# A change to a kernel

A Trainium2 kernel in Tile for eight cores. Each change is traced through the code before it is run; then its result is given, and at the end why.

## The inputs

From the reference program:

~~~python
D_MODEL = 1024
BATCH = 1
SEQ = 256
DEPTH = 2
GRID_W = 64
CTX_LEN = 256
D_FF = 2816
FFN_RES = 0.5
N_MOD = 9
EPS = 1e-6
CONV_CH = 512
CONV_GROUPS = 8
CONV_WIDTH = 31
NA_HEADS = 8
NA_HEAD_DIM = 64
NA_WIDTH = NA_HEADS * NA_HEAD_DIM
NA_WIN_R = 8
NA_WIN_C = 16
EVEN_IN = 2 * CONV_CH + 3 * NA_WIDTH
MIX_WIDTH = CONV_CH + NA_WIDTH
SC_WIDTH = D_MODEL
SC_CONV = 3
N_EVEN = (DEPTH + 1) // 2
N_ODD = DEPTH // 2
kernel_name = "hybrid_conformer_natten_shortconv_dit"
_first_inputs = setup_float32
_narrow_inputs = setup_float32
~~~

The reference program's inputs, by name, type and shape, before any split over the cores:

~~~text
x: bfloat16 [1, 256, 1024]
c: bfloat16 [1, 1024]
ctx: bfloat16 [1, 256, 1024]
c_ctx: bfloat16 [1024]
w_mod: bfloat16 [2, 1024, 9216]
b_mod: bfloat16 [2, 9216]
norm_g: bfloat16 [2, 6, 1024]
ff1_w_gu: bfloat16 [2, 1024, 5632]
ff1_w_down: bfloat16 [2, 2816, 1024]
ff2_w_gu: bfloat16 [2, 1024, 5632]
ff2_w_down: bfloat16 [2, 2816, 1024]
ev_w_in: bfloat16 [1, 1024, 2560]
ev_w_out: bfloat16 [1, 1024, 1024]
ev_dw_w: bfloat16 [1, 31, 512]
ev_dw_b: bfloat16 [1, 512]
ev_ln_g: bfloat16 [1, 512]
ev_ln_b: bfloat16 [1, 512]
ev_rpb: bfloat16 [1, 8, 15, 31]
od_w_in: bfloat16 [1, 1024, 3072]
od_conv_w: bfloat16 [1, 3, 1024]
od_w_out: bfloat16 [1, 1024, 1024]
~~~

## The kernel

This version passes the check below. Parts that the changes do not touch are left out, as marked.

~~~python
import numpy as np
import ml_dtypes
from concourse import mybir
import concourse.bass as bass
RG = [list(range(8))]
BF = mybir.dt.bfloat16
F32 = mybir.dt.float32
I32 = mybir.dt.int32
ALU = mybir.AluOpType
ACTF = mybir.ActivationFunctionType
AX = mybir.AxisListType
EPS = 1e-6
ALL8 = ("core_a", "core_b", "hbm")
MAGIC = 1597374464.0
C2, C1, C0 = 0.38859636, -1.278046, 1.88943646
RK1, RK2 = C1 / C2, C0 / C2
MS = (128, 128, 96)
def input_shard_spec():
    return {
        "ff1_w_down": (None, ALL8, None),
        "ff2_w_down": (None, ALL8, None),
        "ev_dw_w": (None, None, ALL8),
        "ev_dw_b": (None, ALL8),
        "ev_ln_g": (None, ALL8),
        "ev_ln_b": (None, ALL8),
        "ev_rpb": (None, ALL8, None, None),
        "od_conv_w": (None, None, ALL8),
        "od_w_out": (None, ALL8, None),
    }
def _consts():
# ... lines 31 to 34 left out
    cen = np.tile(np.eye(64, dtype=np.float32) - 1.0 / 64.0, (2, 1))
# ... lines 36 to 50 left out
def kernel(tc, ins, outs):
# ... lines 52 to 55 left out
    with es:
        pool = es.enter_context(tc.sbuf_pool(name="sb", bufs=1))
        rot = es.enter_context(tc.sbuf_pool(name="rot", bufs=2))
        pp = es.enter_context(tc.psum_pool(name="pp", bufs=1))
        dram = es.enter_context(tc.tile_pool(name="dr", bufs=1, space=bass.MemoryType.DRAM))
        pid = nc.sync.partition_id()
        def load(out, in_):
            return nc.sync.dma_start(out=out, in_=in_)
        def mm(out, lhsT, rhs, start, stop):
            nc.tensor.matmul(out, lhsT, rhs, start=start, stop=stop)
        def TT(out, a, b, op):
            nc.vector.tensor_tensor(out, a, b, op=op)
        class Lazy:
            def __init__(self, *a, **k):
                self.a, self.t = (a, k), None
            def __getitem__(self, i):
                if self.t is None:
                    self.t = rot.tile(*self.a[0], **self.a[1])
                return self.t[i]
        DEP = mybir.DependencyInfo(mybir.DependencyClass.Sync, mybir.DependencyReason.DATA)
        todo = []
        ev_w = {}
        LAT = {"PE": 0.19, "DVE": 0.13, "ACT": 0.13, "DMA": 0.3, None: 0.0}
        eng_free = {e: 0.0 for e in LAT}
        slots = {"gu": [0.0] * 3, "dn": [0.0], "Y": [0.0], "S": [0.0], "M": [0.0]}
        procs = []
        cur = [None]
        class Ev:
            def __init__(self, t=None):
                self.t = t
            def set(self):
                self.t = cur[0].done
        class Proc:
            def __init__(self, gen, t, prio):
                self.gen, self.t, self.done, self.prio = gen, t, t, prio
                self.req = (None, 0.0, (), None, False)
        logs = []
        def log(k, what):
            logs.append((round(cur[0].done, 1), k, what))
        def spawn(gen, prio=0.0, t=None):
            procs.append(Proc(gen, t if t is not None else (cur[0].done if cur[0] else 0.0), prio))
        def use(eng, dur, evs=(), need=None, nb=False):
            return (eng, dur, evs, need, nb)
        def wait(*evs):
            return (None, 0.0, evs, None, False)
        def D(n, evs=(), nb=False):
            return ("DVE", 0.069 + 0.00104 * n, evs, None, nb)
        def A(n, evs=(), nb=False):
            return ("ACT", 0.06 + 0.00083 * n, evs, None, nb)
        def PEu(n, evs=(), need=None, nb=False):
            return ("PE", 0.059 * n, evs, need, nb)
        def rel(*names):
            for nm in names:
                slots[nm].append(cur[0].done)
        def run():
            while procs:
                best = None
                for p in procs:
                    eng, dur, evs, need, nb, boost = (p.req + (0.0,))[:6]
                    if any(e.t is None for e in evs) or (need and not slots[need]):
                        continue
                    st = max([p.t, eng_free[eng] if eng else 0.0] + [e.t for e in evs] + ([min(slots[need])] if need else []))
                    key = (st + (p.prio + boost if eng else -1.0), st)
                    if best is None or key < best[0]:
                        best = (key, st, p)
                if best is None or (best[2].prio >= 5 and todo and best[1] > max(q.t for q in procs) + 1.0):
                    assert todo, "planner: nothing can run"
                    issue()
                    continue
                if all(q.prio >= 5 for q in procs):
                    return
                _, st, p = best
                eng, dur, evs, need, nb = p.req[:5]
                if need:
                    slots[need].remove(min(slots[need]))
                if eng:
                    eng_free[eng] = st + dur
                p.done = st + dur + LAT[eng]
                p.t = st if nb else p.done
                cur[0] = p
                try:
                    p.req = next(p.gen)
                except StopIteration:
                    procs.remove(p)
                if eng == "DVE":
                    cur[0] = p
                    tick()
        sp_free = [3.6]
        def issue(ev=None):
            item = todo.pop(0)
            dur, fn = item if isinstance(item, tuple) else (0.05, item)
            ld = fn()
            now = cur[0].done if cur[0] else 0.0
            sp_free[0] = max(sp_free[0], now) + 0.46
            eng_free["DMA"] = max(eng_free["DMA"], sp_free[0] + 0.7) + dur
            if ev is not None:
                tc.add_manual_dep(ld.ins, ev.name, DEP, reason="pace")
            for e, left in list(ev_w.values()):
                if e.t is None and len(todo) <= left[0]:
                    e.t = eng_free["DMA"] + 0.4
        def pump(n, ev=None):
            for _ in range(n):
                if todo and ev is None:
                    issue()
        def tick():
            now = cur[0].done
            if not todo or not ev_w["W12"][0] or eng_free["DMA"] > now + 1.3 or sp_free[0] > now + 0.3:
                return
            for ins in reversed(nc.cur_bb.bb.instructions[-6:]):
                if ins.engine == mybir.EngineType.DVE:
                    issue(ins)
                    return
        def group(nm):
            ev_w[nm] = (Ev(), [len(todo)])
        def need(nm):
            return ev_w[nm][0]
        cvals = _consts().astype(ml_dtypes.bfloat16)
        cdram = nc.inline_tensor(cvals, name="ctab")
        ctab = pool.tile([128, cvals.shape[1] - 256], BF, name="ctab")
        ctb2 = pool.tile([128, 256], BF, name="ctb2")
        cc_row = pool.tile([16, 128], BF, name="cc_row")
        nc.scalar.dma_start(out=cc_row[0:8, :], in_=ins["c"][0, :].rearrange("(t f) -> t f", t=8))
        nc.scalar.dma_start(out=cc_row[8:16, :], in_=ins["c_ctx"][:].rearrange("(t f) -> t f", t=8))
        xt = {}
        tokt = Lazy([128, 2, 2, 1024], BF, name="tok", tag="sh1", bufs=1)
        for i, (nm, src) in enumerate((("x", x_in), ("c", ctx_in))):
            for a in range(2):
                xt[nm, a] = tokt[:, i, a, :]
        for a in range(2):
            nc.scalar.dma_start(out=xt["x", a], in_=x_in[0, a * 128:(a + 1) * 128, :])
        load(ctb2[:], cdram[:, 0:256])
        o = 0
        def cut(n):
            nonlocal o
            a = ctab[:, o:o + n]
            o += n
            return a
        anti, wmask, cen, o64, epsr = [cut(n) for n in (128, 256, 64, 64, 16)]
        ident, ones = ctb2[:, 0:128], ctb2[:, 128:256]
        def wm_tile(l, lo, n, nm, tag):
            t = Lazy([128, 8, n], BF, name=nm, tag=tag, bufs=1)
            b = pool.tile([1, n], BF, name=nm + "b")
            src = ins["w_mod"][l].rearrange("(k p) n -> p k n", p=128)
            def ld(ks):
                return (ks.stop - ks.start) * 128 * n * 2 / 330e3, lambda: load(t[:, ks, :], src[:, ks, bass.ds(pid * n + lo, n)])
            return (t, b), [lambda: load(b[:], ins["b_mod"][l:l + 1, bass.ds(pid * n + lo, n)])], ld
        wm0, ldb, ld = wm_tile(0, 0, 256, "wm0", "wma")
        ld(slice(0, 8))[1]()
        ldb[0]()
        def ffn_w(l, which):
            if (l, which) == (1, 2):
                gu = [Lazy([128, 8, 704], BF, name="gu12", tag="sh1", bufs=1)] * 2
            elif (l, which) == (0, 1):
                gu = [pool.tile([128, 4, 704], BF, name=f"gu01{kh}") for kh in range(2)]
            else:
                gu = [pool.tile([128, 8, 704], BF, name=f"gu{l}{which}")] * 2
            dn = pool.tile([128, 3, 1024], BF, name=f"dn{l}{which}") if (l, which) != (1, 2) else Lazy([128, 3, 1024], BF, name="dn12", tag="sh3", bufs=1)
            src = ins[f"ff{which}_w_gu"][l].rearrange("(k p) n -> p k n", p=128)
            two = gu[0] is not gu[1]
            def G(k, lo, n):
                return gu[k // 4][:, k % 4 if two else k, lo:lo + n]
            for kh in range(2):
                for g in range(2):
                    ks = slice(kh * 4, kh * 4 + 4)
                    kd = slice(0, 4) if two else ks
                    todo.append((1.09, lambda ks=ks, kd=kd, g=g, kh=kh: load(gu[kh][:, kd, g * 352:g * 352 + 352], src[:, ks, bass.ds(pid * 352 + g * 2816, 352)])))
            dsrc = ins[f"ff{which}_w_down"][l]
            for a in range(2):
                todo.append((0.8, lambda a=a: load(dn[:, a, :], dsrc[a * 128:(a + 1) * 128, :])))
            todo.append((0.58, lambda: load(dn[0:96, 2, :], dsrc[256:352, :])))
            return G, dn
        W01 = ffn_w(0, 1)
        gn = pool.tile([96, 128], BF, name="gn")
        load(gn[:], ins["norm_g"].rearrange("l j (t f) -> (l j t) f", f=128))
        pump(1)
        todo.append((0.41, lambda: load(ctab[:], cdram[:, 256:])))
        for a in range(2):
            todo.append((0.8, lambda a=a: load(xt["c", a], ctx_in[0, a * 128:(a + 1) * 128, :])))
        group("ctx")
        wm1, ldb, ld = wm_tile(0, 2048, 384, "wm1", "wma")
        todo += ldb + [ld(slice(4 * i, 4 * i + 4)) for i in range(2)]
        group("wm1")
        own = pool.tile([64, 1024], BF, name="own")
        for i, src in enumerate((x_in, ctx_in)):
            for h in range(2):
                todo.append((0.5, lambda i=i, h=h, src=src: load(own[i * 32 + h * 16:i * 32 + h * 16 + 16, :], src[0, bass.ds(pid * 16 + h * 128, 16), :])))
        group("own")
        small = pool.tile([22, 128], BF, name="small")
        nc.gpsimd.memset(small[:], 0.0)
        nc.gpsimd.dma_start(out=small[0:16, 0:64], in_=ins["ev_dw_w"][0, 0:16, :])
        nc.gpsimd.dma_start(out=small[0:15, 64:128], in_=ins["ev_dw_w"][0, 16:31, :])
        for i, nm in enumerate(("ev_dw_b", "ev_ln_g", "ev_ln_b")):
            nc.gpsimd.dma_start(out=small[16 + i:17 + i, 0:64], in_=ins[nm][:, :])
        nc.gpsimd.dma_start(out=small[19:22, :], in_=ins["od_conv_w"][0, :, :])
        tp = pool.tile([15, 128], BF, name="tp")
        nc.gpsimd.memset(tp[:], 0.0)
        nc.gpsimd.dma_start(out=tp[:, 48:79], in_=ins["ev_rpb"][0, 0, :, :])
        tpd = dram.tile([15, 128], BF, name="tpd")
        todo.append(lambda: load(tpd[:, :], tp[:]))
        evw = Lazy([128, 8, 5, 64], BF, name="evw", tag="sh3", bufs=1)
        esrc = ins["ev_w_in"][0].rearrange("(k p) n -> p k n", p=128)
        for j in range(5):
            todo.append((0.73, lambda j=j: load(evw[:, :, j, :], esrc[:, :, bass.ds(pid * 64 + 512 * j, 64)])))
        brev = [pool.tile([128, 4, 64], BF, name=f"brev{t}") for t in range(2)]
        for r in range(4):
            s = tpd[:, :]
            ap = bass.AP(s.tensor, s.offset + (7 - r) * 128, [[1, 64], [128, 4], [1, 64]])
            todo.append(lambda r=r, ap=ap: load(brev[r // 2][(r % 2) * 64:(r % 2) * 64 + 64, :, :], ap))
        evo = pool.tile([128, 1024], BF, name="evo")
        for j in range(2):
            todo.append(lambda j=j: load(evo[64 * j:64 * j + 64, :], ins["ev_w_out"][0, bass.ds(pid * 64 + 512 * j, 64), :]))
        n_early = len(todo)
        group("ev")
        W02 = ffn_w(0, 2)
        group("W02")
        wm1b, ldb, ld = wm_tile(0, 5120, 512, "wm1b", "wma")
        todo += ldb + [ld(slice(4 * i, 4 * i + 4)) for i in range(2)]
        group("wm1b")
        wm2, ldb, ld = wm_tile(1, 0, 1152, "wm2", "wmd")
        todo += ldb + [ld(slice(i, i + 1)) for i in range(8)]
        group("wm2")
        W11 = ffn_w(1, 1)
        group("W11")
        odw = Lazy([128, 8, 3, 128], BF, name="odw", tag="sh2", bufs=1)
        osrc = ins["od_w_in"][0].rearrange("(k p) n -> p k n", p=128)
        for j in range(3):
            for kh in range(2):
                todo.append((0.73, lambda j=j, kh=kh: load(odw[:, 4 * kh:4 * kh + 4, j, :], osrc[:, 4 * kh:4 * kh + 4, bass.ds(pid * 128 + 1024 * j, 128)])))
        odo = pool.tile([128, 1024], BF, name="odo")
        todo.append((0.8, lambda: load(odo[:], ins["od_w_out"][0, :, :])))
        group("od")
        W12 = ffn_w(1, 2)
        group("W12")
        for e, left in ev_w.values():
            left[0] = len(todo) - left[0]
        def bc_t(v):
            return v.unsqueeze(2).to_broadcast([128, 8, 16])
        def bc_k(r):
            return r.unsqueeze(1).to_broadcast([128, 8, 16])
        def t16(nm, dt=F32, bufs=3):
            return rot.tile([128, 8, 16], dt, name=nm, tag=nm, bufs=bufs)
        def g_rsqrt(src, n, res, parts=128, tag="rs", free=None):
            bufs = 1 if n > 16 else 4
            yield D(n)
            y0 = rot.tile([128, n], I32, name=tag + "y0", tag=tag + "y0", bufs=bufs)
            nc.vector.tensor_scalar(y0[0:parts], src.bitcast(I32), -0.5, MAGIC, op0=ALU.mult, op1=ALU.add)
            yf = y0[0:parts].bitcast(F32)
            t = rot.tile([128, n], F32, name=tag + "t", tag=tag + "t", bufs=bufs)
            yield D(n)
            TT(t[0:parts], yf, yf, ALU.mult)
            yield D(n)
            TT(t[0:parts], t[0:parts], src, ALU.mult)
            if free:
                rel(free)
            yield D(n)
            nc.vector.scalar_tensor_tensor(t[0:parts], t[0:parts], RK1, t[0:parts], op0=ALU.add, op1=ALU.mult)
            out = rot.tile([128, n], F32, name=tag + "o", tag=tag + "o", bufs=bufs)
            yield D(n)
            nc.vector.scalar_tensor_tensor(out[0:parts], t[0:parts], RK2, yf, op0=ALU.add, op1=ALU.mult)
            res.append(out)
        def g_xch(out, in_, pattern, stream, kind, ev=None, n=0, dma=0.73):
            with tc.collective(replica_groups=RG, shared_outs=[out], sems=1, stream=stream) as cc:
                (recv,) = cc.sems
                inc = cc.remote_dma_broadcast_einops(out, in_, remote_sem=recv, **{kind: pattern})
                cc.wait_inc(recv, inc, acquire=[out])
            t0 = cur[0].done
            eng_free["DMA"] = max(eng_free["DMA"], t0 + 0.4) + dma
            yield use(None, eng_free["DMA"] + LAT["DMA"] - t0)
            log(stream, "xch %s trig %.1f" % (kind, t0))
        def g_list(items, ev, res=None):
            for eng, dur, fn in items:
                yield use(eng, dur)
                x = fn()
                if res is not None:
                    res.append(x)
            ev.set()
        def g_mod(wm, n, nm, stream, res, npump, evs=()):
            t, b = wm
            nch = n // 128
            for j in range(nch):
                yield use("PE", 0.35, evs, need="M" if j == 0 else None, nb=True)
                if j == 0:
                    ps = pp.tile([128, nch, 2], F32, name="ps_" + nm, tag="M")
# ... lines 339 to 343 left out
            s = pool.tile([128, nch, 2], F32, name="s_" + nm)
            evi = nc.vector.tensor_copy(s[:], ps[:])
            rel("M")
            ev = pool.tile([128, 8, nch, 2], F32, name="e_" + nm)
            yield from g_xch(ev[:], s[:], "R p n c -> S p R n c", stream, "repeat", evi, npump, 0.1)
            res.append(ev[:].rearrange("p r n c -> p (r n) c").rearrange("p (k t) c -> p k t c", t=8))
        def svec(m1, g, nm):
            v = pool.tile([128, 8], F32, name=nm)
            nc.vector.scalar_tensor_tensor(v[:], m1, 1.0, g, op0=ALU.add, op1=ALU.mult)
            return v
        def avec(m2, g, f, nm):
            v = pool.tile([128, 8], F32, name=nm)
            nc.vector.scalar_tensor_tensor(v[:], m2, f, g, op0=ALU.mult, op1=ALU.mult)
            return v
        def mulvec(x, y, nm):
            v = pool.tile([128, 8], F32, name=nm)
            TT(v[:], x[:], y[:], ALU.mult)
            return v
        def g_down(rhs, lhs, nk, st, n, res, evs0, evs1):
            js = ((0, 1, 2, 3), (4, 5, 6, 7))
            first = True
            for part, evs in (([list(range(nk - 1))] if nk > 1 else []) and [(list(range(nk - 1)), evs0)]) + [([nk - 1], evs1)]:
                yield PEu(8 * len(part), evs, "dn" if first else None)
                if first:
                    ps = [pp.tile([128, len(g), 128], F32, name="dnps", tag="dn", bufs=2) for g in js]
                    first = False
                for g, p in zip(js, ps):
                    for jj, j in enumerate(g):
                        for i in part:
                            mm(p[:, jj, :], lhs(i, j), rhs(i), i == 0 and (jj == 0 or nk == 1), i == nk - 1 and (jj == len(g) - 1 or nk == 1))
            snd = rot.tile([128, 8, 8, 16], BF, name="snd" + st, tag="snd" + st, bufs=2 if st in "AB" else 1)
            def ev(gi, a, b, eng):
                def f():
                    g = js[gi]
                    o = snd[:, :, g[a]:g[b - 1] + 1, :].rearrange("p d j t -> p j d t")
                    i_ = ps[gi][:, a:b, :].rearrange("p j (d t) -> p j d t", t=16)
                    return nc.scalar.copy(o, i_) if eng == "ACT" else nc.vector.tensor_copy(o, i_)
                return (eng, (0.06 + 0.00083 * 128 * (b - a)) if eng == "ACT" else 0.07 + 0.00104 * 128 * (b - a), f)
            log(st, "down mm")
            e1, e2 = Ev(), Ev()
            r1, r2 = [], []
            spawn(g_list([ev(0, 0, 4, "DVE")], e1, r1), -0.1)
            spawn(g_list([ev(1, 0, 4, "ACT")], e2, r2), -0.1)
            yield wait(e1, e2)
            rel("dn")
            rcv = rot.tile([128, 8, 128], BF, name="rcv" + st, tag="rcv" + st, bufs=2 if st in "AB" else 1)
            yield from g_xch(rcv[:], snd[:].rearrange("p d j t -> p d (j t)"), "R p S f -> S p R f", st, "rearrange", r2[-1], n)
            res.append(rcv)
        def g_sumsq(sq, res):
            yield use("PE", 0.23, (), "S") + (-0.6,)
            S = pp.tile([128, 16], F32, name="S", tag="S")[:]
            mm(S, ones, epsr, True, False)
            for k in range(8):
                mm(S, ones, sq[:, k, :], False, k == 7)
            log("chain", "S")
            yield from g_rsqrt(S, 16, res, free="S")
            log("chain", "r")
        def g_square(src, res):
            yield A(128)
            sq = t16("sq", BF)
            log("chain", "sq")
            nc.scalar.activation(sq[:], src, ACTF.Square)
            res.append(sq)
        def g_squareY(Y, res):
            yield D(128)
            sq = t16("sq", BF)
            nc.vector.tensor_tensor(sq[:], Y, Y, op=ALU.mult)
            res.append(sq)
        def newX(key):
            return rot.tile([128, 8, 16], F32, name=f"X{key[0]}{key[1]}", tag=f"X{key[0]}{key[1]}", bufs=2)
        def g_sumY(rcv, res):
            yield use("PE", 0.45, (), "Y") + (-0.6,)
            Y = pp.tile([128, 8, 16], F32, name="Y", tag="Y")
            for s in range(8):
                mm(Y[:].rearrange("p k t -> p (k t)"), ident, rcv[:, s, :], s == 0, s == 7)
            res.append(Y)
            log("chain", "Y")
        def g_post(rcv, key, a):
            r = []
            yield from g_sumY(rcv, r)
            Y = r.pop()[:]
            e1 = Ev()
            Z = t16("Z")
            def gz():
                yield D(128)
                TT(Z[:], Y, bc_t(a[:]), ALU.mult)
                rel("Y")
                e1.set()
# ... lines 432 to 442 left out
        def hv_tile(st):
            return rot.tile([128, 8, 8, 16], BF, name="hv" + st, tag="hv" + st, bufs=2 if st in "AB" else 1)
        def g_post_pre(rcv, key, a, s, m0, st, n, res):
# ... lines 446 to 448 left out
            G = t16("G")
            Xn = X[key]
            def gg():
                yield D(128)
                TT(G[:], Xn[:], bc_t(s[:]), ALU.mult)
                e1.set()
# ... lines 455 to 461 left out
            hs = rot.tile([128, 8, 16], BF, name="hs" + st, tag="hs" + st)
# ... lines 463 to 466 left out
        def g_post_send(rcv, key, a, s, sa, st, n, res, evrx):
            r = []
            Xo = X[key]
            Xs = t16("Xs")
            ex, ez, eZ = Ev(), Ev(), Ev()
            def gx():
                yield D(128)
                TT(Xs[:], Xo[:], bc_t(s[:]), ALU.mult)
                ex.set()
            spawn(gx(), 0.3)
            yield from g_sumY(rcv, r)
            Y = r.pop()[:]
            Zs, Z = t16("Zs"), t16("Z")
            def gz():
                yield D(128)
                TT(Zs[:], Y, bc_t(sa[:]), ALU.mult)
                ez.set()
                yield D(128)
                TT(Z[:], Y, bc_t(a[:]), ALU.mult)
                rel("Y")
                eZ.set()
            yield from g_square(Y, r)
            spawn(gz())
            yield from g_sumsq(r.pop(), r)
            rr = r.pop()
            yield D(128, (ez,))
            TT(Zs[:], Zs[:], bc_k(rr[:]), ALU.mult)
            yield D(128, (ex,))
            hs = rot.tile([128, 8, 16], BF, name="hs" + st, tag="hs" + st)
            evi = nc.vector.tensor_tensor(hs[:], Zs[:], Xs[:], op=ALU.add)
            hv = hv_tile(st)
            def grx():
# ... lines 499 to 502 left out
                TT(Xn[:], Z[:], Xo[:], ALU.add)
                X[key] = Xn
                yield from g_square(Xn[:], r)
                yield from g_sumsq(r.pop(), r)
                r2 = r.pop()
                rx = rot.tile([128, 8, 16], F32, name="rx" + st, tag="rx" + st)
                yield from g_xch(rx[:], r2[:], "R p f -> S p R f", "r" + st, "repeat", None, 0, 0.2)
                rxs[key] = rx[:].rearrange("p r t -> p (r t)")
                evrx.set()
            spawn(grx())
            yield from g_xch(hv[:].rearrange("p r k t -> p r (k t)"), hs[:].rearrange("p k t -> p (k t)"), "R p f -> S p R f", st, "repeat", evi, n)
            res.append(hv)
        rxs = {}
        def g_ffn(rhs, W, st, n, res, key=None, bias=None, evrx=(), dn_ev=()):
            G, dn = W
            hid = rot.tile([128, 3, 128], BF, name="hid", tag="hid", bufs=3)
            evs = [Ev(), Ev(), Ev()]
            def g_hid(ps, i):
                M = MS[i]
                sg = rot.tile([128, 128], F32, name="sg", tag="sg", bufs=3)
                if bias is None:
                    yield A(128)
                    nc.scalar.activation(sg[0:M], ps[0:M, 0, :], ACTF.Silu)
                    yield D(128)
                    evh = nc.vector.tensor_tensor(hid[0:M, i, :], sg[0:M], ps[0:M, 1, :], op=ALU.mult)
                    rel("gu")
                else:
                    tg = rot.tile([128, 2, 128], F32, name="tg", tag="tg", bufs=3)
                    yield D(256, evrx)
                    TT(tg[0:M], ps[0:M], rxs[key].unsqueeze(1).to_broadcast([128, 2, 128])[0:M], ALU.mult)
                    rel("gu")
                    yield A(280, tuple(bias[1:]))
                    nc.scalar.activation(sg[0:M], tg[0:M, 0, :], ACTF.Silu, bias=bias[0][0][0:M, i:i + 1])
                    yield D(190)
                    nc.vector.scalar_tensor_tensor(hid[0:M, i, :], tg[0:M, 1, :], bias[0][0][0:M, 3 + i:4 + i], sg[0:M], op0=ALU.add, op1=ALU.mult)
                evs[i].set()
            for i in range(3):
                M = MS[i]
                for g in range(2):
                    yield PEu(8, (), "gu" if g == 0 else None, nb=True)
                    if g == 0:
                        ps = pp.tile([128, 2, 128], F32, name="gups", tag="gu", bufs=3)
                    for k in range(8):
                        mm(ps[0:M, g, :], G(k, g * 352 + i * 128, M), rhs(k), k == 0, k == 7)
                spawn(g_hid(ps, i))
            yield from g_down(lambda i: hid[0:MS[i], i, :], lambda i, j: dn[0:MS[i], i, j * 128:(j + 1) * 128], 3, st, n, res, (evs[0], evs[1]) + tuple(dn_ev), (evs[2],))
        def g_bias(m0, lhs, ms, nm, box, ev, evs=(), t=0.0):
            nn = len(ms)
            yield D(8, evs)
            mb = pool.tile([128, 8], BF, name="mb_" + nm)
            nc.vector.tensor_copy(mb[:], m0())
            for i, M in enumerate(ms):
                yield use("PE", 0.22, (), "M" if i == 0 else None, nb=True)
                if i == 0:
                    ps = pp.tile([128, nn], F32, name="psb_" + nm, tag="M")
                for k in range(8):
                    mm(ps[0:M, i:i + 1], lhs(k, i), mb[:, k:k + 1], k == 0, k == 7)
            yield use(None, 0.4)
            yield A(nn)
            out = pool.tile([128, nn], F32, name="bc_" + nm)
            if 96 in ms:
                for a in (0, 3):
                    nc.scalar.copy(out[:, a:a + 2], ps[:, a:a + 2])
                    nc.scalar.copy(out[0:96, a + 2:a + 3], ps[0:96, a + 2:a + 3])
            else:
                nc.scalar.copy(out[:], ps[:])
            rel("M")
            box.append(out)
            ev.set()
        def ffn_lhs(W):
            return lambda k, i: W[0](k, (i // 3) * 352 + (i % 3) * 128, MS[i % 3])
        X, M = {}, {}
        V = {}
# ... lines 576 to 581 left out
        sc = pool.tile([128, 2, 8], BF, name="sc")
        gT = pool.tile([128, 12, 8], F32, name="gT")
        ev_sc = Ev()
        h0t = Lazy([128, 2, 8, 256], BF, name="h0", tag="sh2", bufs=1)
        ST = {("x", 0): "A", ("x", 1): "B", ("c", 0): "C", ("c", 1): "D"}
        ymix = pool.tile([128, 256], BF, name="ymix")
        ev_y = {0: Ev(), 1: Ev()}
        kk = pool.tile([64, 512], BF, name="kk")
        qq = pool.tile([64, 256], BF, name="qq")
        vv = pool.tile([128, 4, 64], BF, name="vv")
        xg = pool.tile([128, 288], BF, name="xg")
        nc.gpsimd.memset(xg[:], 0.0)
        cx = pool.tile([128, 258], BF, name="cx")
        nc.gpsimd.memset(cx[:], 0.0)
        ev_cx = {0: Ev(), 1: Ev()}
        cw = pool.tile([128, 16, 64], BF, name="cw")
        cb = pool.tile([64, 1], F32, name="cb")
        gsc = pool.tile([64, 1], F32, name="gsc")
        lnv = pool.tile([64, 3], F32, name="lnv")
        ocd = pool.tile([128, 3, 128], BF, name="ocd")
        def p_mod0():
            yield use("ACT", 1.3)
            wu = pool.tile([128, 1], F32, name="wu")
# ... lines 605 to 608 left out
            ps = pp.tile([128, 16], BF, name="ps_c", tag="M")
# ... lines 610 to 623 left out
        def p_gT():
            yield use("PE", 0.1, (), "M")
            psg = pp.tile([128, 96], BF, name="ps_g", tag="M")
            nc.tensor.transpose(psg[:], gn[:], ident[0:96, 0:96])
            yield D(96)
            nc.vector.tensor_scalar(gT[:].rearrange("p j t -> p (j t)"), psg[:], 32.0 * C2, None, op0=ALU.mult)
            rel("M")
            ev_gT.set()
        def p_own():
            yield use("PE", 0.5, (need("own"),), "M")
            pso = pp.tile([128, 8, 64], BF, name="ps_own", tag="M")
            for k in range(8):
                nc.tensor.transpose(pso[:, k, :], own[:, k * 128:(k + 1) * 128], ident[0:64, 0:64])
            for i, nm in enumerate("xc"):
                for h in range(2):
                    yield D(128)
                    X[nm, h] = newX((nm, h))
                    nc.vector.tensor_copy(X[nm, h][:], pso[:, :, i * 32 + h * 16:i * 32 + h * 16 + 16])
            rel("M")
            ev_own.set()
        def p_mod1():
            r = []
            yield wait(ev_own)
            yield from g_mod(wm1, 384, "m1", "mod", r, 1, (need("wm1"),))
            m1 = r[0]
            yield D(250)
            for ci, nm in enumerate("xc"):
                V["a0" + nm] = avec(m1[:, 0, :, ci], gT[:, 1, :], 0.5, "a0" + nm)
                V["s1" + nm] = svec(m1[:, 2, :, ci], gT[:, 2, :], "s1" + nm)
                V["m01" + nm] = m1[:, 1, :, ci]
            ev_m1.set()
            yield use(None, 0.0, (Ev(30.0),))
            r = []
            yield from g_mod(wm1b, 512, "m1b", "mod", r, 1, (need("wm1b"),))
            mb = r[0]
            V["m02"] = mb[:, 1, :, 0]
            yield D(8)
            V["a1"] = avec(mb[:, 0, :, 0], gT[:, 3, :], 1.0, "a1")
            yield D(8)
            V["s2"] = svec(mb[:, 2, :, 0], gT[:, 4, :], "s2")
            yield D(8)
            V["sa1"] = mulvec(V["a1"], V["s2"], "sa1")
            yield D(8)
            V["a2"] = avec(mb[:, 3, :, 0], gT[:, 5, :], 0.5, "a2")
            ev_m1b.set()
            yield wait(need("W02"))
            yield from g_bias(lambda: V["m02"], ffn_lhs(W02), MS + MS, "f02", box["02"], ev_b["02"])
        def p_mod2():
            yield use(None, 0.0, (Ev(50.0), ev_y[0]))
            r = []
            yield from g_mod(wm2, 1152, "m2", "mod", r, 1, (need("wm2"),))
            m2 = r[0]
            for k3 in range(3):
                yield D(8)
                V["ls", k3] = svec(m2[:, 3 * k3 + 1, :, 0], gT[:, 6 + 2 * k3, :], f"ls{k3}")
                if k3 == 0:
                    yield D(8)
                    V["sa2"] = mulvec(V["a2"], V["ls", 0], "sa2")
                    ev_m2.set()
                else:
                    yield D(8)
                    V["sa3" if k3 == 1 else "sa4"] = mulvec(V["la", k3 - 1], V["ls", k3], f"sa{k3 + 2}")
                yield D(8)
                V["la", k3] = avec(m2[:, 3 * k3 + 2, :, 0], gT[:, 7 + 2 * k3, :], 1.0 if k3 == 1 else 0.5, f"la{k3}")
                V["lm", k3] = m2[:, 3 * k3, :, 0]
            ev_m2b.set()
            yield wait(need("W11"))
            yield from g_bias(lambda: V["lm", 0], ffn_lhs(W11), MS + MS, "f11", box["11"], ev_b["11"])
            yield use(None, 6.0)
            yield wait(need("od"))
            yield from g_bias(lambda: V["lm", 1], lambda k, i: odw[:, k, i, :], (128, 128, 128), "od", box["od"], ev_b["od"])
            yield use(None, 6.0)
            yield wait(need("W12"))
            yield from g_bias(lambda: V["lm", 2], ffn_lhs(W12), MS + MS, "f12", box["12"], ev_b["12"])
        def p_consts():
            yield use("PE", 0.1, (need("ev"),), "M")
            psw = pp.tile([128, 22], BF, name="ps_w", tag="M")
            nc.tensor.transpose(psw[:], small[:], ident[0:22, 0:22])
            wT = pool.tile([128, 22], F32, name="wT")
            lnb16 = pool.tile([64, 1], BF, name="lnb16")
            yield D(16)
            nc.vector.tensor_copy(wT[:], psw[:])
            nc.vector.tensor_copy(lnb16[:], psw[0:64, 16:17])
            nc.vector.tensor_scalar(gsc[:], psw[0:64, 17:18], C2, None, op0=ALU.mult)
            nc.vector.tensor_copy(lnv[:], psw[0:64, 16:19])
            rel("M")
            for j in range(16):
                nc.gpsimd.tensor_scalar(cw[:, j, :], cen, wT[:, j:j + 1], None, op0=ALU.mult)
            yield use("PE", 0.05, (), "M")
            psb = pp.tile([64, 1], F32, name="ps_b", tag="M")
            mm(psb[:], cen[0:64, :], lnb16[:], True, True)
            yield D(1)
            nc.vector.tensor_copy(cb[:], psb[:])
            rel("M")
            for t in range(2):
                nc.gpsimd.tensor_tensor(brev[t][:].rearrange("p r w -> p (r w)"), brev[t][:].rearrange("p r w -> p (r w)"), wmask, op=ALU.add)
            for j in range(3):
                nc.gpsimd.tensor_scalar(ocd[:, j, :], ident, wT[:, 19 + j:20 + j], None, op0=ALU.mult)
            ev_cc.set()
        def p_first(key):
# ... lines 724 to 726 left out
            ss = pool.tile([128, 1], F32, name=f"ss_{nm}{a}")
            junk = rot.tile([128, 1024], BF, name="junk", tag="big")
# ... lines 729 to 732 left out
            r = []
            yield from g_rsqrt(ss[:], 1, r, tag="rs0")
            yield D(320)
            nc.vector.tensor_scalar(t, t, r[0][:], None, op0=ALU.mult)
            slot = "gu" if nm == "x" else "M"
            phs = []
            if nm == "x":
                for g in range(2):
                    yield use("PE", 0.43, (), slot) + (-0.4,)
                    ph = pp.tile([128, 4, 128], BF, name="ph", tag=slot, bufs=3)
                    phs.append(ph)
                    for k in range(4):
                        nc.tensor.transpose(ph[:, k, :], t[:, (4 * g + k) * 128:(4 * g + k + 1) * 128], ident)
            else:
                yield use("PE", 0.5, (), slot) + (-0.4,)
                ph = pp.tile([128, 8, 128], BF, name="ph", tag=slot)
                phs = [ph[:, 0:4, :], ph[:, 4:8, :]]
# ... lines 750 to 755 left out
            def fa(k):
                return ("ACT", 0.35, lambda: nc.scalar.activation(h[:, k, a * 128:(a + 1) * 128], phs[k // 4][:, k % 4, :], ACTF.Identity, bias=m0[:, k:k + 1], scale=s0[:, k:k + 1]))
            def fd(k):
                return ("DVE", 0.25, lambda: nc.vector.tensor_scalar(h[:, k, a * 128:(a + 1) * 128], phs[0][:, k, :], s0[:, k:k + 1], m0[:, k:k + 1], op0=ALU.mult, op1=ALU.add))
            if nm == "x":
                spawn(g_list([fa(k) for k in range(4, 8)], e1))
                spawn(g_list([fd(k) for k in range(4)], e2))
                yield wait(e1, e2)
                rel("gu", "gu")
            else:
                spawn(g_list([fa(k) for k in range(8)], e1))
                yield wait(e1)
                rel("M")
        def p_conv():
            yield use("PE", 1.75, (ev_glu[0], ev_glu[1], ev_cc), "gu")
            cvp = pp.tile([64, 256], F32, name="cvp", tag="gu", bufs=3)
            for j in range(16):
                mm(cvp[:], cw[:, j, :], xg[:, j:j + 256], j == 0, j == 15)
            d2 = pool.tile([64, 256], BF, name="d2")
            yield A(256, nb=True)
            nc.scalar.activation(d2[:], cvp[:], ACTF.Square, bias=cb[:])
            dd = pool.tile([64, 256], F32, name="dd")
            yield D(256)
            nc.vector.tensor_scalar(dd[:], cvp[:], cb[:], None, op0=ALU.add)
            rel("gu")
            yield PEu(2, (), "gu")
            vp = pp.tile([64, 256], F32, name="vp", tag="gu", bufs=3)
            mm(vp[:], o64[0:64, :], d2[:], True, True)
            vs = pool.tile([64, 256], F32, name="vs")
            yield D(256)
            nc.vector.tensor_scalar(vs[:], vp[:], EPS, None, op0=ALU.add)
            rel("gu")
            r = []
            yield from g_rsqrt(vs[:], 256, r, parts=64, tag="rsc")
            yield D(256)
            TT(dd[:], dd[:], r[0][0:64], ALU.mult)
            yield A(256)
            nc.scalar.activation(ymix[0:64, :], dd[:], ACTF.Silu, bias=lnv[:, 2:3], scale=gsc[:])
            ev_conv.set()
        def p_half(key):
# ... lines 796 to 807 left out
            hc = rot.tile([128, 8, 8, 16], BF, name="hc", tag="big")
            ehc = Ev()
            spawn(g_list([("DVE", 0.6, lambda: nc.vector.tensor_copy(hc[:].rearrange("p k r t -> p r k t"), hv[:]))], ehc), 0.0)
            if lat:
                yield PEu(8, (), "gu")
                psa = pp.tile([128, 128], F32, name="evpa", tag="gu", bufs=3)
                for k in range(8):
                    mm(psa[:], evw[:, k, 0:2, :].rearrange("p a b -> p (a b)"), hv[:, :, k, :], k == 0, k == 7)
                def gglu():
                    yield A(128)
                    sgt = rot.tile([64, 128], F32, name="sgt", tag="sgt")
                    nc.scalar.activation(sgt[:], psa[64:128, :], ACTF.Tanh, scale=0.5)
                    yield D(128)
                    glu = rot.tile([64, 128], F32, name="glu", tag="glu")
# ... lines 822 to 831 left out
                ps = pp.tile([128, 2, 128], F32, name="evps", tag="gu", bufs=3)
# ... lines 833 to 838 left out
            else:
                yield PEu(8, (), "gu")
                ps = pp.tile([128, 2, 128], F32, name="evps", tag="gu", bufs=3)
# ... lines 842 to 856 left out
            Sp = pp.tile([128, 512], F32, name="Sp", tag="gu", bufs=3)
# ... lines 858 to 860 left out
            nm_ = rot.tile([128, 1], F32, name="nmax", tag="nmax")
            nc.vector.tensor_reduce(nm_[:], Sp[:], axis=AX.X, op=ALU.max, negate=True)
            yield A(512)
            P = rot.tile([128, 512], BF, name="P", tag="P")
            den = rot.tile([128, 1], F32, name="den", tag="den")
# ... lines 866 to 868 left out
            rd = rot.tile([128, 1], F32, name="rd", tag="rd")
            nc.vector.reciprocal(rd[:], den[:])
            yield D(64)
            dg = rot.tile([128, 128], BF, name="dg", tag="dg")
            nc.vector.tensor_scalar(dg[:], ident, rd[:], None, op0=ALU.mult)
            yield PEu(4, (), "dn")
            PTs = [pp.tile([128, 2, 128], F32, name="PT", tag="dn", bufs=2) for _ in range(2)]
            for kt in range(4):
                mm(PTs[kt // 2][:, kt % 2, :], P[:, kt * 128:(kt + 1) * 128], dg[:], True, True)
            pt = rot.tile([128, 4, 128], BF, name="pt", tag="pt")
            e1, e2 = Ev(), Ev()
            spawn(g_list([("ACT", 0.28, lambda: nc.scalar.copy(pt[:, 0:2, :], PTs[0][:]))], e1))
            spawn(g_list([("DVE", 0.33, lambda: nc.vector.tensor_copy(pt[:, 2:4, :], PTs[1][:]))], e2))
            yield PEu(4, (e1, e2), "gu")
            rel("dn")
            yb = pp.tile([128, 128], F32, name="yb", tag="gu", bufs=3)
# ... lines 885 to 906 left out
            ps = pp.tile([128, 3, 128], F32, name="odps", tag="gu", bufs=3)
# ... lines 908 to 912 left out
            tg = rot.tile([128, 2, 128], F32, name="tg", tag="tg", bufs=3)
# ... lines 914 to 918 left out
            cs = rot.tile([128, 128], F32, name="cs", tag="cs")
# ... lines 920 to 924 left out
            bg = rot.tile([128, 128], F32, name="bg", tag="bg")
# ... lines 926 to 928 left out
            cp = pp.tile([128, 128], F32, name="cp", tag="gu", bufs=3)
# ... lines 930 to 932 left out
            ym2 = rot.tile([128, 128], BF, name="ym2", tag="ym2")
# ... lines 934 to 944 left out
            fs = rot.tile([128, 8, 16], BF, name="hs" + st, tag="hs" + st)
# ... lines 946 to 948 left out
            po = [pp.tile([16, 4, 128], BF, name="po", tag="dn", bufs=2) for _ in range(2)]
            for k in range(8):
                nc.tensor.transpose(po[k // 4][:, k % 4, :], fs[:, k, :], ident)
            xo = rot.tile([16, 8, 128], BF, name="xo", tag="xo")
            e1, e2 = Ev(), Ev()
            spawn(g_list([("ACT", 0.5, lambda: nc.scalar.copy(xo[:, 0:4, :], po[0][:]))], e1))
            spawn(g_list([("DVE", 0.5, lambda: nc.vector.tensor_copy(xo[:, 4:8, :], po[1][:]))], e2))
            yield wait(e1, e2)
            rel("dn")
            fo = rot.tile([128, 1024], BF, name="fo", tag="big")
            yield from g_xch(fo[:], xo[:].rearrange("t k p -> t (k p)"), "R t f -> S (R t) f", st, "repeat")
            nc.sync.dma_start(out=outs[0][0, h * 128:(h + 1) * 128, :], in_=fo[:])
        def p_warm():
            while True:
                yield use("PE", 0.14, (), "M") + (-9.75,)
                junk = pp.tile([128, 256], F32, name="junkp", tag="M")
                mm(junk[:], ident, ctb2[:], True, True)
                rel("M")
        with tc.manual_schedule(engines={mybir.EngineType.PE, mybir.EngineType.DVE, mybir.EngineType.Activation}):
            spawn(p_mod0(), -0.4, 1.0)
            spawn(p_half(("x", 0)), 0.0, 3.3)
            spawn(p_half(("x", 1)), 0.02, 5.6)
            spawn(p_gT(), 0.0, 5.6)
            spawn(p_half(("c", 0)), 0.04, 13.5)
            spawn(p_half(("c", 1)), 0.06, 14.0)
            spawn(p_own(), -0.3, 18.0)
            spawn(p_mod1(), -0.3, 18.0)
            spawn(p_consts(), -0.2, 22.0)
            spawn(p_conv(), 0.1)
            spawn(p_mod2(), 0.2)
            spawn(p_warm(), 10.0, 8.0)
            run()
        print("PLAN", max(eng_free.values()), {k: round(v.t, 1) for k, v in (("m0", ev_m0), ("m1", ev_m1), ("m1b", ev_m1b), ("m2", ev_m2), ("kvA", ev_kv["x", 0]), ("kvD", ev_kv["c", 1]), ("conv", ev_conv), ("y0", ev_y[0]), ("cx0", ev_cx[0]), ("cx1", ev_cx[1]))}, len(todo), " | ".join(map(str, sorted(logs))))
~~~

## The check

Each version is built for the chip and then run in the instruction-level simulator with its race detector on. The run must end, and the outputs must be finite and agree with the reference within bounds. A version can fail by a data race, a semaphore race, a deadlock, NaN or inf, wrong values, a read of memory that it has not written, or a refusal by the build. The simulator fills memory that was never written with NaN and refuses most reads of bytes that still belong to an earlier tile. Tile gives a tile its slot at its first write; tiles of one tag take their slots in the order in which the code first writes them, while other ready work may be reordered; a deadlock over slots is found when the kernel is built. The race detector takes semaphore waits and drains, with what follows from them, as order. Queue order serves between TensorE's matmuls and transposes, except in the row-tile case below; on another engine it does not order a compute instruction's write after an earlier compute instruction's read, whatever the distance. It also counts as data races, when nothing orders them, two engines on one PSUM bank and 32-partition quadrant, reads included; two matmuls from different row tiles of one tiling mode into one bank and quadrant; and two Pool instructions in which different Q7 cores both read or both write the same 16 partitions, the cores being counted from each operand's start partition. A wait on an engine's compute instruction covers its earlier compute instructions. Most reads of SBUF or PSUM bytes last written under another tensor's name are refused, padding included.

## Change 1, to the kernel above

~~~diff
--- before.py
+++ after.py
@@ -108,6 +108,7 @@
             for nm in names:
                 slots[nm].append(cur[0].done)
         def run():
+            idle = 0
             while procs:
                 best = None
                 for p in procs:
@@ -118,9 +119,11 @@
                     key = (st + (p.prio + boost if eng else -1.0), st)
                     if best is None or key < best[0]:
                         best = (key, st, p)
-                if best is None or (best[2].prio >= 5 and todo and best[1] > max(q.t for q in procs) + 1.0):
+                idle = idle + 1 if best is not None and best[2].prio >= 5 else 0
+                if best is None or idle > 30:
                     assert todo, "planner: nothing can run"
                     issue()
+                    idle = 0
                     continue
                 if all(q.prio >= 5 for q in procs):
                     return
@@ -141,6 +144,7 @@
                     cur[0] = p
                     tick()
         sp_free = [3.6]
+        hold = [0]
         def issue(ev=None):
             item = todo.pop(0)
             dur, fn = item if isinstance(item, tuple) else (0.05, item)
@@ -159,7 +163,7 @@
                     issue()
         def tick():
             now = cur[0].done
-            if not todo or not ev_w["W12"][0] or eng_free["DMA"] > now + 1.3 or sp_free[0] > now + 0.3:
+            if not todo or hold[0] or eng_free["DMA"] > now + 1.0 or sp_free[0] > now + 0.3:
                 return
             for ins in reversed(nc.cur_bb.bb.instructions[-6:]):
                 if ins.engine == mybir.EngineType.DVE:
@@ -294,7 +298,9 @@
             return r.unsqueeze(1).to_broadcast([128, 8, 16])
         def t16(nm, dt=F32, bufs=3):
             return rot.tile([128, 8, 16], dt, name=nm, tag=nm, bufs=bufs)
-        def g_rsqrt(src, n, res, parts=128, tag="rs", free=None):
+        def g_rsqrt(src, n, res, parts=128, tag="rs", free=None, boost=0.0):
+            def D(n):
+                return ("DVE", 0.069 + 0.00104 * n, (), None, False, boost)
             bufs = 1 if n > 16 else 4
             yield D(n)
             y0 = rot.tile([128, n], I32, name=tag + "y0", tag=tag + "y0", bufs=bufs)
@@ -380,6 +386,7 @@
                     return nc.scalar.copy(o, i_) if eng == "ACT" else nc.vector.tensor_copy(o, i_)
                 return (eng, (0.06 + 0.00083 * 128 * (b - a)) if eng == "ACT" else 0.07 + 0.00104 * 128 * (b - a), f)
             log(st, "down mm")
+            hold[0] += 1
             e1, e2 = Ev(), Ev()
             r1, r2 = [], []
             spawn(g_list([ev(0, 0, 4, "DVE")], e1, r1), -0.1)
@@ -387,16 +394,19 @@
             yield wait(e1, e2)
             rel("dn")
             rcv = rot.tile([128, 8, 128], BF, name="rcv" + st, tag="rcv" + st, bufs=2 if st in "AB" else 1)
+            hold[0] -= 1
             yield from g_xch(rcv[:], snd[:].rearrange("p d j t -> p d (j t)"), "R p S f -> S p R f", st, "rearrange", r2[-1], n)
             res.append(rcv)
-        def g_sumsq(sq, res):
+        def g_sumsq(sq, res, crit=True):
             yield use("PE", 0.23, (), "S") + (-0.6,)
             S = pp.tile([128, 16], F32, name="S", tag="S")[:]
             mm(S, ones, epsr, True, False)
             for k in range(8):
                 mm(S, ones, sq[:, k, :], False, k == 7)
             log("chain", "S")
-            yield from g_rsqrt(S, 16, res, free="S")
+            hold[0] += crit
+            yield from g_rsqrt(S, 16, res, free="S", boost=-0.3 if crit else 0.0)
+            hold[0] -= crit
             log("chain", "r")
         def g_square(src, res):
             yield A(128)
@@ -489,9 +499,9 @@
             spawn(gz())
             yield from g_sumsq(r.pop(), r)
             rr = r.pop()
-            yield D(128, (ez,))
+            yield D(128, (ez,)) + (-0.3,)
             TT(Zs[:], Zs[:], bc_k(rr[:]), ALU.mult)
-            yield D(128, (ex,))
+            yield D(128, (ex,)) + (-0.3,)
             hs = rot.tile([128, 8, 16], BF, name="hs" + st, tag="hs" + st)
             evi = nc.vector.tensor_tensor(hs[:], Zs[:], Xs[:], op=ALU.add)
             hv = hv_tile(st)
@@ -503,7 +513,7 @@
                 TT(Xn[:], Z[:], Xo[:], ALU.add)
                 X[key] = Xn
                 yield from g_square(Xn[:], r)
-                yield from g_sumsq(r.pop(), r)
+                yield from g_sumsq(r.pop(), r, False)
                 r2 = r.pop()
                 rx = rot.tile([128, 8, 16], F32, name="rx" + st, tag="rx" + st)
                 yield from g_xch(rx[:], r2[:], "R p f -> S p R f", "r" + st, "repeat", None, 0, 0.2)
@@ -666,6 +676,7 @@
             yield D(8)
             V["a2"] = avec(mb[:, 3, :, 0], gT[:, 5, :], 0.5, "a2")
             ev_m1b.set()
+            cur[0].prio = 0.2
             yield wait(need("W02"))
             yield from g_bias(lambda: V["m02"], ffn_lhs(W02), MS + MS, "f02", box["02"], ev_b["02"])
         def p_mod2():
@@ -734,7 +745,7 @@
             yield from g_rsqrt(ss[:], 1, r, tag="rs0")
             yield D(320)
             nc.vector.tensor_scalar(t, t, r[0][:], None, op0=ALU.mult)
-            slot = "gu" if nm == "x" else "M"
+            slot = "gu" if nm == "x" else "YS"[a]
             phs = []
             if nm == "x":
                 for g in range(2):
@@ -765,7 +776,7 @@
             else:
                 spawn(g_list([fa(k) for k in range(8)], e1))
                 yield wait(e1)
-                rel("M")
+                rel(slot)
         def p_conv():
             yield use("PE", 1.75, (ev_glu[0], ev_glu[1], ev_cc), "gu")
             cvp = pp.tile([64, 256], F32, name="cvp", tag="gu", bufs=3)
~~~

### Trace

1. The hunks in diff order.
 - `run`: `idle` counts consecutive picks of a process with prio ≥ 5, and `idle > 30` calls `issue()`. It touches the place of the `todo` loads among the other instructions.
 - `tick`: `hold[0]` replaces the `W12` test, and 1.3 becomes 1.0.
 - `g_rsqrt`: a local `D` carries `boost`.
 - `g_down`: `hold[0]` goes up, then down, around the `dnps` evacuation.
 - `g_sumsq`: gains `crit`, and holds and boosts around the rsqrt.
 - `g_post_send`: two DVE requests gain -0.3, and `grx` passes `False`.
 - `p_mod1`: prio becomes 0.2 after `ev_m1b`.
 - `p_first`: the `c` halves put `ph` in PSUM tag `Y` (a=0) or `S` (a=1) instead of `M`, and `rel(slot)` follows.

2. Request tuples. Is a six-element request legal everywhere? `run` reads `(p.req + (0.0,))[:6]`, so five elements gain a zero and six keep their boost. The pick uses `p.req[:5]`. The inner `D(n)` returns `("DVE", ..., (), None, False, boost)`, six long. Every call in `g_rsqrt` is `D(n)` with one argument, and the inner body builds the tuple itself, so there is no recursion. `D(128, (ez,)) + (-0.3,)` is also six. Legal.

3. The idle counter. `p_warm` costs 0.14 + 0.19 = 0.33 µs a trip in the plan, so 31 consecutive picks need about 10 µs in which nothing else sorts ahead. First trips: `idle` is 1, 2, ...; any other pick resets it. At 31, `assert todo` runs, then `issue()`, then `idle = 0`.
 Can the assert fire with `todo` empty? The old condition contained `and todo`; the new one does not. With `todo` empty, the `issue` loop has set every group event through `len(todo) <= left[0]`, so no process waits for a load that is still to be traced. The remaining gaps are exchanges: 0.4 + 0.73 + 0.3, about 1.5 µs, or four or five warm trips. The `use(None, 6.0)` pauses belong to one process while the A and B chains go on. `Ev(50.0)` also waits on `ev_y[0]`, so the chains are still working then. A 10 µs hole with an empty list is not visible.

4. The dropped `W12` test: `ev_w["W12"][0]` is an `Ev` object without a truth method, so `not` of it was always False. Nothing is lost.

5. `hold` balance. `hold = [0]` is bound before any generator runs. In `g_down` the `+= 1` follows the matmuls and the `-= 1` follows `rel("dn")`; between them stands only `yield wait(e1, e2)`, whose events two spawned lists set. `g_sumsq` adds and subtracts the same `crit`. Two streams in overlap give 2, then 1, then 0. While held, loads merely wait, and they resume at a later DVE instruction or through `idle`.

6. Can later or earlier loads break data? `todo.pop(0)` keeps the order of the loads, so only their place among other instructions moves. A consumer behind `need(...)` cannot be traced before its group was issued: `g_mod` takes `need("wm1")`, `need("wm1b")`, `need("wm2")`; the biases wait on `W02`, `W11`, `od`, `W12`; `p_consts` waits on `ev`. For `W01` there is no group of its own, and the lines of `p_half` that start its FFN are left out. If a matmul on `gu01` were traced before its load, it would read unwritten bytes.
 The pacing can be followed partway. `pump(1)` leaves sp_free at 4.06 and the DMA clock at 5.85, so the next load is allowed from about 4.85. Each 1.09 item then pushes the limit about 1.09 further, so four `gu01` loads are allowed by about 7. The x halves start at 3.3 and 5.6, and each has at least six printed DVE requests. The modulation wait before the first FFN is not printed. The 0.3 µs tightening is small against this, but this place cannot be closed in full.

7. Slots reused by early loads. `wm1b` shares `wma` with `wm1`, bufs=1. If its load is queued before the `m1` matmuls are traced, it waits for their release. Those matmuls need `wm1` and `own`, and both stand ahead of `wm1b` in `todo`. `dn12` follows `evw` in `sh3`, `odw` follows `h0` in `sh2`, and `gu12` follows the tokens in `sh1`; these are the late entries of the list. An added dependency points from an already traced DVE instruction to the load. No cycle is seen.

8. The PSUM move. Banks: gu 3, dn 2, Y 1, S 1, M 1 make 8, as before. `ph` is 8 × 128 × 2 = 2048 bytes per partition, exactly one 2 KiB bank; `Y` needs 512 bytes and `S` 64. So the tags still take one bank each.
 Does the planner guard them? `slots` has `"Y": [0.0]` and `"S": [0.0]`, and `use("PE", 0.5, (), slot)` removes the entry. `rel(slot)` comes after `wait(e1)`, once all eight `fa` reads are emitted. `"YS"[a]` gives Y for a=0 and S for a=1, once each. A later `g_sumY` or `g_sumsq` can be traced only after that, so the slot wait points back to finished readers. Conversely, `ph` needs the entry that `rel("Y")` or `free="S"` returns.

9. Stale bits and bytes. Per the Trainium skill's PSUM page, a transpose of 2-byte elements overwrites and never accumulates, and `first_mm` clears the bits of the whole bank on the quadrants written. `Y` starts with `s == 0` over all 128 columns, and `S` with `mm(S, ones, epsr, True, False)`. Old `ph` bytes are neither added nor read. ScalarE reads bf16 from PSUM, which that page allows at element alignment. Tile orders PE against ACT on the bank.

10. Rotating tiles under the new order. `tg` has three buffers, and `rel("gu")` comes before its last reader, which waits on `ev_b`. If bias 02 came late, a fourth `tg` write could precede the first tile's reader on DVE. Now p_mod1 drops to prio 0.2 after `ev_m1b`. But `wm1b` lies behind `W02` in `todo`, so `need("W02")` is already met there. What remains is 48 one-column matmuls and small copies, while the FFN2 input still has an rsqrt and an exchange ahead. A 0.2 µs handicap does not reverse that. `rs` tiles have four buffers, and the boost drains them sooner.

11. `cur[0].prio = 0.2` acts on the process just resumed, since `run` sets `cur[0] = p` before `next`.

12. Weighing. No fault follows from the printed lines. The riskiest new access is the `ph` transposes into banks `Y` and `S`, closed by `rel(slot)` after `yield wait(e1)`. The remaining doubt is the `W01` pacing in unprinted lines, and an order that overfills a rotating tag. The forecast is that the version passes.

Verdict before the run: it passes the check (chance of passing: 76 in 100).

### Result

The version deadlocked.

~~~text
concourse.bass_interp.DeadlockException: Deadlock detected!
Tile tg_2398 (needed by I-2410, InstTensorTensor from kernel.py::67) is waiting for a slot of tag 'tg' (without tag= or offset=, a tile's tag is its name) of pool 'rot' (bufs=3); all of that tag's slots are held by tg_2278, tg_2306, tg_2354.
If the tiles on a line above must be live at the same time, raise bufs= for their tag or give some of them another tag.
Core 0, ins I-2411, InstDMACopy from kernel.py::63 deadlocked waiting for instruction I-2410, InstTensorTensor from kernel.py::67 to complete in instruction I-2411
Core 0, ins I-2431, InstTensorTensor from kernel.py::67 deadlocked waiting for instruction I-2410, InstTensorTensor from kernel.py::67 to start in instruction I-2431
Core 0, ins I-2432, InstDMACopy from kernel.py::63 deadlocked waiting for instruction I-2431, InstTensorTensor from kernel.py::67 to complete in instruction I-2432
Core 0, ins I-2432, InstDMACopy from kernel.py::63 deadlocked waiting for instruction I-2411, InstDMACopy from kernel.py::63 to start in instruction I-2432
Core 0, ins I-2443, InstTensorTensor from kernel.py::67 deadlocked waiting for instruction I-2431, InstTensorTensor from kernel.py::67 to start in instruction I-2443
Core 0, ins I-2444, InstDMACopy from kernel.py::63 deadlocked waiting for instruction I-2432, InstDMACopy from kernel.py::63 to start in instruction I-2444
Core 0, ins I-2503, InstTensorScalarPtr from kernel.py::547 deadlocked waiting for instruction I-2443, InstTensorTensor from kernel.py::67 to start in instruction I-2503
Core 0, ins I-2504, InstDMACopy from kernel.py::63 deadlocked waiting for instruction I-2503, InstTensorScalarPtr from kernel.py::547 to complete in instruction I-2504
Core 0, ins I-2504, InstDMACopy from kernel.py::63 deadlocked waiting for in
~~~

## Trying a fix

Step 10 named the mechanism and dismissed it. I-2410, a line 67 `TT`, writes `tg_2398`, while `tg_2278`, `tg_2306` and `tg_2354` hold all three slots. I-2503, the line 547 reader, stands behind I-2410 in the fixed DVE order; the message is cut after I-2504. In `g_hid`, `rel("gu")` follows the `tg` write, so another stream can write a fourth tile while the readers wait for `bias[1:]`. Likely `cur[0].prio = 0.2`, with the held loads, delayed that bias. The planner must count `tg`: take an entry before the write and return it after the last reader. More buffers would cost SBUF. The projection after `odps` shares the tag, so it must count too.

~~~diff
--- before.py
+++ after.py
@@ -78,5 +78,5 @@
         LAT = {"PE": 0.19, "DVE": 0.13, "ACT": 0.13, "DMA": 0.3, None: 0.0}
         eng_free = {e: 0.0 for e in LAT}
-        slots = {"gu": [0.0] * 3, "dn": [0.0], "Y": [0.0], "S": [0.0], "M": [0.0]}
+        slots = {"gu": [0.0] * 3, "dn": [0.0], "Y": [0.0], "S": [0.0], "M": [0.0], "tg": [0.0] * 3}
         procs = []
         cur = [None]
@@ -539,5 +539,5 @@
                 else:
                     tg = rot.tile([128, 2, 128], F32, name="tg", tag="tg", bufs=3)
-                    yield D(256, evrx)
+                    yield use("DVE", 0.335, evrx, "tg")
                     TT(tg[0:M], ps[0:M], rxs[key].unsqueeze(1).to_broadcast([128, 2, 128])[0:M], ALU.mult)
                     rel("gu")
@@ -546,4 +546,5 @@
                     yield D(190)
                     nc.vector.scalar_tensor_tensor(hid[0:M, i, :], tg[0:M, 1, :], bias[0][0][0:M, 3 + i:4 + i], sg[0:M], op0=ALU.add, op1=ALU.mult)
+                    rel("tg")
                 evs[i].set()
             for i in range(3):
@@ -916,4 +917,5 @@
             hv = r2[0]
             yield PEu(16, (), "gu", nb=True)
+            yield use(None, 0.0, (), "tg")
             ps = pp.tile([128, 3, 128], F32, name="odps", tag="gu", bufs=3)
             for g, o in ((1, 0), (2, 1), (0, 2)):
@@ -942,4 +944,5 @@
                 mm(cp[:], ocd[:, j, :], cx[:, h * 128 + j:h * 128 + j + 128], j == 0, j == 2)
             yield D(190)
+            rel("tg")
             ym2 = rot.tile([128, 128], BF, name="ym2", tag="ym2")
             nc.vector.scalar_tensor_tensor(ym2[:], bg[:], bo[:, 0:1], cp[:], op0=ALU.add, op1=ALU.mult)
~~~

A fourth `tg` write is now traced only after an earlier tile's last reader, so its slot wait points backwards. The projection keeps its entry until `ym2`; at most two such holders leave one for the FFN tiles, whose bias needs only `M`, so the planner should not stall. No memory is added. The risks are unprinted lines around `odps` and `ym2`, where the last reader is only likely placed, and a changed order that overfills another rotating tag. Chance of passing: 77 in 100.

The patched version passed the check.

The run confirms that this order builds and passes in the simulator; the patched version was not run on a chip. Counting `tg` in `g_hid` cures the fault. It gives up no possible order, since on the fixed DVE order a fourth `tg` write could never run ahead of the reader that frees its slot, but `gu` entries can be held longer meanwhile. The two hunks at `odps` and `ym2` rest on a guess at left-out lines: no run tested them alone, and they may hold an entry longer than needed. That a late bias held the readers back, and what delayed it, stays unproven.

## Why change 1 failed

The rule comes from the slot allocation and the fixed DVE order of `manual_schedule`: a write that waits for a slot cannot stand ahead of the reader that must free it. The same `g_hid` lines stand in the passing kernel, where only the planned times protected them; `slots` had no entry for `tg`.

On a chip. The build stops while the instructions are being ordered, so no program exists and nothing reaches a chip.

The trace in hindsight. Step 10 reached the place and closed it wrongly. It dismissed the fourth write with "A 0.2 µs handicap does not reverse that", a timing estimate with no closing line. Measured from the -0.3 with which `p_mod1` was spawned, the shift is 0.5, not 0.2. It also weighed only bias 02, although 11 and 12 feed the same branch through `p_mod2`.

The printed code showed the gap: one `g_ffn` call alone fills `bufs=3`, and nothing in the planner keeps a second call from being under way at that branch. The change moves load times and priorities, which were the only protection.

Step 5's "loads merely wait" missed that a delayed load can delay a bias and so reorder DVE. Step 6 is slightly off: after 4.85 the next limits are 6.10 and 7.35, 1.25 apart rather than 1.09, because issue time adds 0.16. Step 10's remark that the boost drains the `rs` tiles sooner holds only for the calls with `crit`; `grx` passes `False` and gets no boost. Neither step 12's ranking nor its forecast of a pass follows once step 10 stays open.

To carry over. When a change retimes a planner that fixes engine order, check each rotating tag whose tile is held across a `yield`: unless the planner counts that tag's slots, or something else puts a release first, `bufs` writes plus one can be queued ahead of the first release.
